# A change to a kernel

A Trainium2 kernel in raw Bass. Each change is traced through the code before it is run; then its result is given, and at the end why.

## The inputs

From the reference program:

~~~python
D_MODEL = 1024
BATCH = 1
SEQ = 512
DEPTH = 2
N_MEM = 256
RMS_EPS = 1e-6
N_SUBNORMS = 6
ML_HEADS = 4
ML_QK_DIM = D_MODEL // 2 // ML_HEADS
ML_V_DIM = D_MODEL // ML_HEADS
ML_CHUNK = 64
ML_GATE_CAP = 15.0
ML_IN_WIDTH = 2 * ML_HEADS * ML_QK_DIM + 2 * D_MODEL + 2 * ML_HEADS
SB_HEADS = 16
SB_HEAD_DIM = D_MODEL // SB_HEADS
SB_BLOCK = 128
XA_HEADS = 4
XA_HEAD_DIM = D_MODEL // XA_HEADS
D_FF = -(-8 * D_MODEL // (3 * 256)) * 256
N_ML_LAYERS = (DEPTH + 1) // 2
N_SB_LAYERS = DEPTH // 2
DEPTH_2 = 1
N_META = 16
HGRN_HEAD_V = 128
HGRN_WIDTH = D_MODEL // 2
HGRN_HEADS = HGRN_WIDTH // HGRN_HEAD_V
HGRN_EXPAND = 128
HGRN_KDIM = HGRN_HEADS * HGRN_EXPAND
CHUNK = 64
POOL_WINDOWS = (2, 4, 8, 16)
POOL_GROUPS = len(POOL_WINDOWS)
POOL_WIDTH = D_MODEL // 2
POOL_GROUP_DIM = POOL_WIDTH // POOL_GROUPS
D_FF_2 = 2816
CONV_WIDTH = 3
EPS = 1e-6
LOG_FLOOR = 1e-30
SPLITS = (HGRN_KDIM, HGRN_KDIM, HGRN_WIDTH, HGRN_WIDTH, POOL_WIDTH, D_MODEL, D_MODEL)
def setup_inputs(seed=0):
    out = dict(first_inputs(seed))
    for name, value in second_inputs(seed + 1).items():
        if name != "x":
            out[name + "_2"] = value
    return out
def setup_inputs(seed=0):
    import zlib
    import numpy as np
    out = dict(_drawn_inputs(seed))
    spreads = {}
    factors = {'ml_head_gain': 2.762,
     'meta_tokens_2': 2.862,
     'mix_norm_post_2': 3.044,
     'hgrn_out_norm_2': 5.481,
     'pool_scale_2': 4.024,
     'ffn_norm_post_2': 3.34,
     'ffn_conv_b_2': 8.0}
    for name, (base, spread) in spreads.items():
        noise = np.random.default_rng([zlib.crc32(name.encode()), seed]).standard_normal(out[name].shape)
        drawn = base * np.exp(spread * noise) if base else spread * noise
        out[name] = __import__('jax').numpy.asarray(drawn.astype(out[name].dtype))
    for name, factor in factors.items():
        out[name] = (out[name] * factor).astype(out[name].dtype)
    return out
~~~

## The kernel

This version passes the check below. Parts that the changes do not touch are left out, as marked.

~~~python
from contextlib import ExitStack
import numpy as np
import concourse.bass as bass
from concourse import mybir
from concourse.alu_op_type import AluOpType as ALU
F32 = mybir.dt.float32
F32R = mybir.dt.float32r
I32 = mybir.dt.int32
ACT = mybir.ActivationFunctionType
AX = mybir.AxisListType
P = 128
D = 1024
DT = D // P
S = 512
# ... lines 15 to 29 left out
RING = 6
LAND = 6
# ... lines 32 to 40 left out
HALF_VEC = {"hg_out": 0, "pool_scale": 1, "lower": 2}
# ... lines 42 to 51 left out
class Signal:
    def __init__(self, sem):
        self.sem, self.n = sem, 0
    def up(self, by=1):
        self.n += by
        return self.sem, by
    def now(self):
        return self.sem, self.n
    def at(self, n):
        return self.sem, n
class Map:
    def __init__(self, nc):
        self.nc = nc
        self.at = -(-nc.sbuf_base // 64) * 64
    def place(self, name, shape, dt=F32, over=None):
        size = 4 * int(np.prod(shape[1:]))
        at = self.at if over is None else over
        if over is None:
# ... lines 70 to 74 left out
for _n, _w in (("ident", P), ("ones", P), ("neg_suffix", P), ("causal", P), ("sel", ML_H * P), ("reset", N),
# ... lines 76 to 81 left out
def shape_constants():
# ... lines 83 to 87 left out
    put("neg_suffix", np.where(s >= t, -1.0, 0.0))
# ... lines 89 to 93 left out
    for n, b in enumerate(LEVELS):
# ... lines 95 to 109 left out
SPAN = 1280
SB_PS, SB_AT = (1024, 128, 512, 0), (768, 128, 512, 0)
SB_PART = ((0, 768), (768, 1280))
# ... lines 113 to 124 left out
    at, before = 0, []
# ... lines 126 to 137 left out
def build(nc, units, xT, memT, vecs_d, gates_w, gates_b, pool_w, conv_d, consts_d, masks_d, out):
    assert units.shape[0] == UNITS
    ctx = ExitStack()
    with ctx:
# ... lines 142 to 144 left out
        sem = lambda name: Signal(ctx.enter_context(nc.semaphore(name)))
# ... lines 146 to 175 left out
        ps = ctx.enter_context(nc.psum_tensor("ps", [P, 8, 512], F32))
# ... lines 177 to 185 left out
        def halves(name, at, *shape):
            assert at + int(np.prod(shape)) <= ARENA
            v = sb(name, [P, *shape], F32R, over=arena_at + 4 * at)
            return v[(slice(None),) * (1 + len(shape))]
# ... lines 190 to 207 left out
        zeros_like = lambda w: zrow[:, 0:1].broadcast_to([P, w])
        ones_row = lambda n: const("ones")[0:n, 0:1].broadcast_to([n, S])
        flat = ps[:, :, :].rearrange("p b n -> p (b n)")
        ml_qT, ml_kT, ml_og = area(0, 4, S), area(2048, 4, S), area(8192, 8, S)
        ml_v = area(12288, 4, D)
        M_bc, floor_bc = area(16384, 4, S), area(18432, 4, S)
        gw, gb = area(20480, DT, 36), area(20480 + DT * 36, 4)
        sel_all = area(20480 + DT * 36 + 4, ML_H * P)
        gw_hi, gw_lo = (halves(f"gw{n}", 21504 + n * DT * 36, DT, 36) for n in range(2))
        rows = tmp
        ig, lf = rows[0:4, 0, 0:S], rows[0:4, 1, 0:S]
        w1, w2 = rows[0:4, 2, 0:S], rows[0:4, 3, 0:S]
        floor_rows = rows[32:36, 3, 0:S]
        ml_w = area(4096, 2, SPAN)
        ml_h = area(22528, 4, S)
        den = [acc[:, 0:S], rstd_y[:, 0:S]]
        y_mix = area(0, 8, S)
        mem_in = area(4096, DT, MEM)
        m_hi, m_lo = halves("m_hi", 6144, DT, MEM), halves("m_lo", 8192, DT, MEM)
        rstd_m, m_sum, m_sq = tmp[:, 3, 0:MEM], tmp[:, 2, 0:MEM], tmp[:, 0:2, 0:MEM]
        xa_k_hi, xa_v_hi, xa_q_hi = (halves(*a_) for a_ in (("xa_k_hi", 10240, DT, MEM), ("xa_v_hi", 12288, 2, D), ("xa_q_hi", 14336, 8, S)))
        xa_k_lo, xa_v_lo, xa_q_lo = (halves(*a_) for a_ in (("xa_k_lo", 18432, DT, MEM), ("xa_v_lo", 20480, 2, D), ("xa_q_lo", 6144, 8, S)))
        xa_kT, xa_v, xa_qT = area(18432, DT, MEM), area(20480, 2, D), area(6144, 8, S)
        Pn, pT_hi, pT_lo = area(4096, 8, MEM), halves("xa_pT_hi", 0, 4, S), halves("xa_pT_lo", 2048, 4, S)
        mx, sm = tmp[:, 0, 0:8], tmp[:, 1, 0:8]
        sb_qT, sb_kT = area(0, 8, S), area(4096, 8, S)
# ... lines 234 to 240 stand in the diff
        q_tile, k_tile = (lambda i: sb_q_lo[:, i, :]), (lambda i: sb_k_lo[:, i, :])
        u_tiles = lambda k: [u_hi[:, k, XS], u_lo[:, k, XS]]
        UNSTACKED = 2
        STACKED = {0: split_hi[0:4], 1: split_hi[4:8], 3: u_tiles(6) + u_tiles(7), 4: split_hi[0:4], 5: split_hi[4:8],
                   6: [q_tile(0), k_tile(0), q_tile(1), k_tile(1)], 7: [q_tile(2), k_tile(2), q_tile(3), k_tile(3)]}
        KEYS_LO = {i: STACKED[i][3] if i < 2 else u_tiles(5)[(i + 1) % 2] for i in STACKED}
        SPLITS_BEFORE = {0: 4, 1: 4, 2: 6, 3: 8, 4: 10, 5: 12, 6: 14, 7: 16}
# ... lines 248 to 254 stand in the diff
        b_hi, b_lo = halves("b_hi", 2 * HN, DT, N), halves("b_lo", 4 * HN, DT, N)
        proj = area(0, 20, N)
        f, vp, q_hg, iT, g_hg = (proj[:, 4 * n:4 * n + 4, :] for n in range(5))
        mix_dst = lambda o: (f, q_hg, iT, vp, g_hg)[o // 4][:, o % 4, :] if o < 20 else gate_ahead(o - 20)
        flat_hn = lambda n: area(n * HN, HN)
        kT_hg, aT_hg, low_f = area(5 * HN, 4, N), area(6 * HN, 4, N), area(6 * HN, HN)
        work = 7 * HN
        masks = area(work, len(LEVELS), P).bitcast(I32)
        late = ARENA - N - 4 * META - 4 * P
        reset, inv = area(late, N), area(late + N, 4, META)
        pool_w_sb = area(late + N + 4 * META, 4, P)
        bufs, _a = {}, work + 896
        for name, size in (("e0", 1024), ("e1", 1024), ("a0", 1024), ("a1", 1024), ("sc", 1024), ("state", 512),
                           ("i_tok", 512), ("k_tok", 512)):
            bufs[name] = area(_a, size)
            _a += size
        o_hg = sq[:, :, :].rearrange("p a n -> p (a n)")[:, 0:1024]
        ee, ac = [bufs["e0"], bufs["e1"]], [bufs["a0"], bufs["a1"]]
        sc, state, i_tok, k_tok = (bufs[n] for n in ("sc", "state", "i_tok", "k_tok"))
        lb, lb1, gam = small[:, 0, :], small[:, 1, :], small[:, 2, :]
        decay_all = small[:, 2:4, :].rearrange("p a b -> p (a b)")
        low = vecs[:, len(VEC) * DT + 4 * HALF_VEC["lower"]:len(VEC) * DT + 4 * HALF_VEC["lower"] + 4]
        sg = area(7 * HN, 16, N)
        gate_ahead = lambda o: (area(_a, N), area(_a + N, N), acc, rstd_y)[o]
        assert _a + 2 * N <= late
        y_mix2 = area(2 * DT * N, DT, N)
        landed = [sem(f"unit_landed{j}") for j in range(LAND)]
        unit_hi, unit_lo, unit_done = sem("unit_hi"), sem("unit_lo"), sem("unit_multiplied")
        x_loaded = [sem(f"x_loaded{n}") for n in range(DT // 2)]
        vecs_loaded, consts_loaded, gates_loaded, mem_loaded, mix_loaded, stored = (
            sem(n) for n in ("vecs_loaded", "consts_loaded", "gates_loaded", "mem_loaded", "mix_loaded", "out_stored"))
        full = [sem(f"bank{b}_full") for b in range(8)]
        emptied = [sem(f"bank{b}_emptied") for b in range(8)]
        act_own, dve_own, pool_own = sem("act_own"), sem("dve_own"), sem("pool_own")
        eps_set = sem("eps_set")
        x_new, u_hi_at, u_lo_at, x_sq, x_sum, rstd_at = (sem(n) for n in ("x_new", "u_hi", "u_lo", "x_squared", "x_summed", "rstd"))
        y_sum, rstd_y_at, y_sq = sem("y_summed"), sem("rstd_y"), sem("y_squared")
        mem_hi_at, mem_lo_at, mem_sq_at, mem_sum_at, rstd_m_at = (sem(n) for n in ("mem_hi", "mem_lo", "mem_squared", "mem_summed", "rstd_mem"))
        o_hi_at, o_lo_at = sem("mixed_hi"), sem("mixed_lo")
        ml_gate_v, ml_gate_s, ml_gw_hi, ml_gw_lo = (sem(n) for n in ("ml_gate_dve", "ml_gate_act", "ml_gw_hi", "ml_gw_lo"))
        ml_og_at, ml_arg, ml_exp, ml_s, ml_sq, ml_r, ml_scaled = (
            sem(n) for n in ("ml_og", "ml_args", "ml_decays", "ml_weights", "ml_num_squared", "ml_h_rstd", "ml_h_scaled"))
# ... lines 297 to 303 stand in the diff
        hg_qk, hg_i, hg_arg, hg_eA, hg_eB, hg_k, hg_q, hg_sc, hg_it, hg_kt, hg_st, hg_ke, hg_o, hg_osq, hg_r, hg_end = (
            sem(n) for n in ("hg_qk", "hg_i", "hg_args", "hg_exp_k", "hg_exp_q", "hg_keys", "hg_queries", "hg_scores", "hg_i_tok",
                             "hg_k_tok", "hg_state", "hg_ends", "hg_o", "hg_o_squared", "hg_rstd", "hg_normed"))
        sg_at, z_at, b_hi_at, b_lo_at, gate_scaled = (sem(n) for n in ("sg", "z", "branch_hi", "branch_lo", "gate_scaled"))
        holder = {}
        ready_at, emptied_at, emptied_by, banks_at = {}, {}, {}, {}
        def holds(name, banks, ready):
            s = emptied[banks[0]]
            s.n += 1
            ready_at[name], emptied_at[name], emptied_by[name], banks_at[name] = ready, (s.sem, s.n), (s.sem, 1), banks
            for b in banks:
                holder[b] = emptied_at[name]
        def u_rhs(k, c0, c1):
            return u_hi[:, k, c0:c1], u_lo[:, k, c0:c1]
        def xo_rhs(k, c0, c1):
            return xa_q_hi[:, k, c0 - META:c1 - META], xa_q_lo[:, k, c0 - META:c1 - META]
        def m_rhs(k, c0, c1):
            return m_hi[:, k, c0:c1], m_lo[:, k, c0:c1]
        def hid_rhs(k, c0, c1):
            return hid_hi[:, k, c0:c1], hid_lo[:, k, c0:c1]
        def hid_cols(k, c0, c1):
            return hid_rhs(k, c0 - META, c1 - META)
        def b_rhs(k, c0, c1):
            return b_hi[:, k, c0:c1], b_lo[:, k, c0:c1]
        def u_tok(k, b):
            cols = slice(META + b * P, META + (b + 1) * P)
            return u_hi[:, k, cols], u_lo[:, k, cols]
        def m_tok(k, b):
# ... lines 332 to 338 left out
        def tensor_engine():
# ... lines 340 to 348 left out
            def tile(u, q, k, rhs, parts, banks, first, last, at=0):
                await_weights(u, q // (UT // 2))
                hi = w_hi[:, u % RING, q * P:(q + 1) * P]
                lo = w_lo[:, u % LAND, q * P:(q + 1) * P]
                for h, (w, which) in enumerate(((hi, 0), (hi, 1), (lo, 0))):
# ... lines 354 to 357 left out
            def output(name, o, outs, rhs, parts, banks, arrive=None):
                await_empty(banks)
                tiles = outs[o]
                for n, (uj, q, k) in enumerate(tiles):
# ... lines 362 to 367 left out
            def outputs(name, outs, rhs, parts, banks_of, first=0, last=None):
                for o in range(first, len(outs) if last is None else last):
                    output(name, o, outs, rhs, parts, banks_of(o))
            def mean(name, sum_, parts, bank):
                for b, (c0, c1) in enumerate(parts):
# ... lines 373 to 375 left out
            def last_outputs(p, name, outs, rhs, banks_of, other_bank):
                first = DT - LAST[p]
                for h, (c0, c1) in enumerate(Y_HALVES[p]):
                    for o in range(first, DT):
# ... lines 380 to 382 left out
                        for n, (uj, q, k) in enumerate(tiles):
# ... lines 384 to 394 left out
            def half_head(n, name, banks_of, abreast, part_of=None):
# ... lines 396 to 401 left out
                def half_tile(o, h, k):
                    part, bank, at = place(o, h)
                    if k == 0 and (h == 0 or at == 0):
                        await_empty([bank])
                    return tile(UNIT[name] + o, k, k, u_rhs, [part], [bank], k == 0, k == UT - 1, at)
# ... lines 407 to 440 left out
            def by_token(name, u_, n_blocks, between=(), bank=None):
                between, bank = dict(between), bank or (lambda g, b: n_blocks * g + b)
                for g in range(2):
                    for b in range(n_blocks):
                        await_empty([bank(g, b)])
                    for j in range(4):
                        u = UNIT[name] + 4 * g + j
                        for kk in range(2):
                            await_weights(u, kk)
                            k, cols = 2 * j + kk, slice(kk * 4 * P, (kk + 1) * 4 * P)
                            for b in range(n_blocks):
                                u_h, u_l = u_(k, b)
                                for n, (a_, w_) in enumerate(((u_h, w_hi[:, u % RING]), (u_l, w_hi[:, u % RING]), (u_h, w_lo[:, u % LAND]))):
# ... lines 454 to 470 left out
            def mlstm():
# ... lines 472 to 479 left out
                for k in range(DT):
                    for n, (g_, u_) in enumerate(((gw_hi, u_hi), (gw_hi, u_lo), (gw_lo, u_hi))):
# ... lines 482 to 503 left out
                def scores(h):
                    B0 = 3 * (h % 2)
                    await_empty([B0, B0 + 1, B0 + 2])
                    for b in range(4):
                        a0 = 512 * B0 + AT[b]
                        ins = pe.matmul(flat[:, a0:a0 + S - b * P], ml_kT[:, h, b * P:(b + 1) * P], ml_qT[:, h, b * P:S],
                                        start=b != 3, stop=b != 1, skip_group_check=True)
                    ins.then_inc(*full[B0].up())
                    holds(("ml_s", h), [B0, B0 + 1, B0 + 2], full[B0].now())
                def weighted(h, n, lhs):
                    B0 = 3 * (h % 2)
                    for b in range(4):
                        ins = pe.matmul(ps[:, B0 + n, b * P:S], lhs(b), ml_w[:, h % 2, AT[b]:AT[b] + S - b * P],
                                        start=b == 0, stop=b == 3, skip_group_check=True)
# ... lines 518 to 536 left out
                scores(0)
                scores(1)
                for h in range(ML_H):
                    denominator(h)
                    if 1 <= h < ML_H - 1:
                        scores(h + 1)
# ... lines 543 to 559 left out
            def attend_memory(l):
# ... lines 561 to 580 left out
                def scores(h):
                    B0 = 2
                    pe.wait_ge(*xa_q_lo_at.at(8 * l + 2 * h + 2))
                    pe.wait_ge(*xa_kv_lo_at.at(8 * l + 4))
                    await_empty([B0, B0 + 1])
                    for b in range(4):
                        at = 0
                        for n in range(2):
                            o, cols = 2 * h + n, slice(b * P, (b + 1) * P)
                            for q_, k_ in ((xa_q_hi, xa_k_hi), (xa_q_hi, xa_k_lo), (xa_q_lo, xa_k_hi)):
                                ins = pe.matmul(ps[:, B0 + b // 2, (b % 2) * MEM:(b % 2 + 1) * MEM], q_[:, o, cols], k_[:, o, :],
                                                start=at == 0, stop=at == 5)
                                at += 1
                    ins.then_inc(*full[B0].up())
                    holds(("xa_s", l, h), [B0, B0 + 1], full[B0].now())
# ... lines 596 to 630 left out
                scores(0)
                queries(3, 4)
                turned(0)
                scores(1)
# ... lines 635 to 637 left out
                scores(2)
# ... lines 639 to 643 left out
                scores(3)
# ... lines 645 to 675 left out
            def stick_breaking():
# ... lines 677 to 679 left out
                outputs("sb_q", SQUARE, u_rhs, ONE, wide, 5)
                outputs("sb_k", SQUARE, u_rhs, ONE, lambda o: wide(o + 2))
                columns("sb", rstd[:, XS], 4, 0)
                def z(h, i):
                    if i == UNSTACKED:
                        R, q_hi, k_hi = slice(64 * h, 64 * h + 64), u_hi[:, 4, XS], u_lo[:, 4, XS]
                        products = ((k_hi, q_hi), (k_hi, q_tile(i)), (k_tile(i), q_hi))
                        if h == 0:
                            pe.wait_ge(*sb_split.at(SPLITS_BEFORE[i]))
                    else:
                        qh0, k0, qh1, ql1 = STACKED[i]
                        R, k_ = slice(0, P), (k0, k_tile(i))[h]
                        products = ((k_, (qh0, qh1)[h]), (k_, (q_tile(i), ql1)[h]))
                        if h == 0:
                            pe.wait_ge(*sb_stacked.at(16 * STACKS_BEFORE[i]))
                    for n, blocks in enumerate(((3, 1, 2), (0,))):
                        if i:
                            pe.wait_ge(*(sb_a0, sb_a)[n].at(2 * (i - 1) + h + 1))
                        for b in blocks:
                            for at, (k_, q_) in enumerate(products):
                                pe.matmul(block(h, b), k_[R, b * P:(b + 1) * P], q_[R, b * P:S],
                                          start=b != 1 and at == 0, stop=False, skip_group_check=True)
                        for b in ((1, 2), (0,))[n]:
                            cols = 2 * P if b == 1 else P
                            at = 3 * 512 * h + SB_PS[3 if b == 1 else b]
                            ins = pe.matmul(flat[:, at:at + cols], ident_r, sb_fill[:, 0:cols], start=False, stop=False, skip_group_check=True)
                        ins.then_inc(*full[3 * h].up())
# ... lines 707 to 725 stand in the diff
                def mixed(o, k0, k1):
                    await_empty(four(o))
                    for k in range(k0, k1):
                        pe.wait_ge(*o_lo_at.at(8 + k + 1))
                        ins = tile(UNIT["sb_out"] + o, k, k, u_rhs, ONE, four(o), k == 0, k == UT - 1)
                    if k1 == UT:
                        ins.then_inc(*unit_done.up())
                        holds(("sb_out", o), four(o), unit_done.at(UNIT["sb_out"] + o + 1))
                def times_v(i):
                    pe.wait_ge(*sb_a.at(2 * i + 2))
                    if i >= 2:
                        pe.wait_ge(*o_lo_at.at(8 + i - 1))
                    for b in range(4):
                        for h in range(2):
                            ins = pe.matmul(ps[64 * h:64 * h + 64, 6 + i % 2, b * P:S], sb_v[:, b, i * P + 64 * h:i * P + 64 * h + 64],
                                            aT_of(h, i)[:, SB_AT[b]:SB_AT[b] + S - b * P], start=b == 0, stop=b == 3, skip_group_check=True)
                    ins.then_inc(*full[6 + i % 2].up())
                    ready_at["sb_av", i] = full[6 + i % 2].now()
                def first_scores():
                    await_empty([0, 1, 2])
                    pe.wait_ge(*sb_c.at(1))
                    z(0, 0)
                by_token("sb_v", u_tok, 4, [((3, 1), first_scores)], lambda g, b: 4 - g + b)
                sums(0, 0)
                await_empty([3, 4, 5])
                z(1, 0)
                await_empty([6, 7])
                busy(7, ident_r, sb_fill, 5)
                for i in range(SB_H // 2):
# ... lines 755 to 761 left out
                    if not more:
                        pe.wait_ge(*sb_a.at(2 * i + 1))
# ... lines 764 to 859 left out
            def mix():
# ... lines 861 to 869 left out
                for o in range(GATES_AHEAD, 16):
# ... lines 871 to 873 left out
                    if o in (5, 8, 11, 14):
# ... lines 875 to 877 left out
                        for b, (c0, c1) in enumerate(GATE_PARTS):
# ... lines 879 to 898 left out
        def scalar_engine():
# ... lines 900 to 907 left out
            def rsqrt_mean(name, parts, width, dst, raised, last=None):
                for b, (c0, c1) in enumerate(parts):
# ... lines 910 to 915 left out
                act.activation(dst[:, a:z] if last is None else last, dst[:, a:z], ACT.Exp, scale=-0.5).then_inc(*raised.up())
# ... lines 917 to 936 left out
            def out_and_norm(p, name, outs, y, y_parts, following, steps=None):
# ... lines 938 to 974 left out
                for k in range(DT):
                    if k in HI_BEFORE_SQUARE[n]:
                        hi_to(UNIT[following] + 5 + HI_BEFORE_SQUARE[n].index(k))
                    if n == 6 and k in UNSCALED_BEFORE_SQUARE:
                        for o, part in UNSCALED_BEFORE_SQUARE[k]:
                            unscaled(o, part)
                    square_step(n, k)
            def unscaled(o, part):
                act.wait_ge(*ready_at["mix_in", o])
                (c0, c1), b = TWO[part], banks_at["mix_in", o][part]
                ins = act.activation(mix_dst(o)[:, c0:c1], ps[:, b, 0:c1 - c0], ACT.Copy)
                if part:
# ... lines 987 to 1219 left out
            def stick_breaking():
# ... lines 1221 to 1225 left out
                for n, (name, by) in enumerate((("ones", -1.0), ("neg_suffix", 1.0), ("ident", 1.0))):
                    act.activation(sums_c[:, n * P:(n + 1) * P], const(name), ACT.Copy, scale=by)
                for n in range(3):
                    ins = act.activation(sb_fill[:, n * P:(n + 1) * P], const("neg_suffix"), ACT.Copy, scale=1e30 if n < 2 else 0.0)
                ins.then_inc(*sb_c.up())
                own_at = {}
                def part(h, n):
                    return sp_[:, h, SB_PART[n][0]:SB_PART[n][1]]
                def absolute(h, i, n):
# ... lines 1235 to 1237 left out
                    act.activation(part(h, n), scores(h, n), ACT.Abs).then_inc(*act_own.up())
                    own_at["abs", h, n] = act_own.now()
                def exponential(h, i, n):
                    act.wait_ge(*own_at["abs", h, n])
                    act.activation(part(h, n), part(h, n), ACT.Exp, scale=-1.0).then_inc(*act_own.up())
                    own_at["exp", h, n] = act_own.now()
                def log1p(h, i, n):
                    act.wait_ge(*own_at["exp", h, n])
                    act.activation(part(h, n), part(h, n), ACT.Ln, bias=1.0).then_inc(*sb_ab.up())
                def weights(h, i, n):
                    at, (a, z_) = 2 * i + h, SB_PART[n]
# ... lines 1249 to 1252 left out
                    act.activation(aT_of(h, i)[:, a:z_], scores(h, n), ACT.Exp).then_inc(*(sb_a0, sb_a)[n].up())
# ... lines 1254 to 1309 left out
            def hgrn(n_pass, nt, T, c0):
# ... lines 1311 to 1321 left out
                for n, B in enumerate(levels):
                    e_, hb = ee[n % 2], B // 2
                    own = by_head(e_).rearrange("p h (n b) -> p h n b", b=B)
                    act.wait_ge(*hg_arg.at(before + n_pass + n + 1))
                    act.activation(own[:, :, :, 0:hb], own[:, :, :, 0:hb], ACT.Exp, scale=-1.0).then_inc(*hg_eA.up())
                    act.activation(own[:, :, :, hb:B], own[:, :, :, hb:B], ACT.Exp).then_inc(*hg_eB.up())
# ... lines 1328 to 1423 left out
        def vector_engine():
            def own():
                dve.wait_ge(*dve_own.now())
            def low_step(n, k, h=0):
# ... lines 1428 to 1430 left out
                dve.scalar_tensor_tensor(u_lo[:, k, a:z], x[:, k, a:z], col(gain, k), u_hi[:, k, a:z].bitcast(F32),
                                         ALU.mult, ALU.subtract).then_inc(*u_lo_at.up())
            def add(p, y, k, h=0):
# ... lines 1434 to 1447 left out
                dve.scalar_tensor_tensor(addend, y_, col(POST[p], k), r, ALU.mult, ALU.mult).then_inc(*dve_own.up())
                own()
                dve.tensor_tensor(x[:, k, c0:c1], x[:, k, c0:c1], addend, ALU.add).then_inc(*x_new.up())
            def square_sums(n):
                c0, c1 = PRE[n][1][0][0], N
                for k in range(1, DT):
# ... lines 1454 to 1460 left out
                    dve.tensor_tensor(sum_, sum_, s_, ALU.add).then_inc(*x_sum.up())
            def out_and_norm(p, name, y, a, w, following=True):
                first, n = DT - LAST[p], p + 1
                dve.memset(acc[:, :], 0.0).then_inc(*dve_own.up())
                def square(o, ready, c0, c1):
                    dve.wait_ge(*ready)
                    dve.tensor_tensor(sq[:, o % 2, c0:c1], y[:, o, c0 - a:c1 - a], y[:, o, c0 - a:c1 - a], ALU.mult).then_inc(*dve_own.up())
                    own()
# ... lines 1469 to 1472 left out
                def added_up(o, c0, c1):
                    dve.tensor_tensor(acc[:, c0:c1], acc[:, c0:c1], sq[:, o % 2, c0:c1], ALU.add).then_inc(*y_sum.up())
# ... lines 1475 to 1479 left out
                for h in range(2):
                    for k in range(DT):
                        add(p, y, k, h)
# ... lines 1483 to 1492 left out
            def scaled(name, o, dst, parts, scale=None):
                dve.wait_ge(*ready_at[name, o])
                for (c0, c1), b in zip(parts, banks_at[name, o]):
                    w0 = c0 - parts[0][0]
                    v, p_ = dst[:, w0:w0 + c1 - c0], ps[:, b, 0:c1 - c0]
                    if scale is None:
# ... lines 1499 to 1512 left out
            def y_out(p, name, y, a, w, after=lambda o: None):
                dve.memset(acc[:, :], 0.0).then_inc(*dve_own.up())
                for o in range(DT):
                    dve.wait_ge(*emptied_at[name, o])
                    dve.tensor_tensor(sq[:, o % 2, 0:w], y[:, o, :], y[:, o, :], ALU.mult).then_inc(*dve_own.up())
                    own()
                    dve.tensor_tensor(acc[:, a:a + w], acc[:, a:a + w], sq[:, o % 2, 0:w], ALU.add).then_inc(*y_sum.up())
                    dve.wait_ge(*y_sum.now())
                    after(o)
            def mlstm():
                dve.memset(eps[:, :], EPS).then_inc(*eps_set.up())
                dve.memset(zrow[:, :], 0.0).then_inc(*dve_own.up())
# ... lines 1525 to 1532 left out
                dve.tensor_tensor(gw_lo, gw, gw_hi.bitcast(F32), ALU.subtract).then_inc(*ml_gw_lo.up())
# ... lines 1534 to 1539 left out
                for o in range(DT):
                    scaled("ml_og", o, ml_og[:, o, :], ONE)
                    if o == 0:
                        dve.wait_ge(*ready_at["ml_gates"])
                        dve.tensor_tensor(ig, ps[0:4, 4, :], rstd[0:4, XS], ALU.mult).then_inc(*dve_own.up())
                        dve.tensor_tensor(rows[32:36, 1, 0:S], ps[32:36, 4, :], rstd[32:36, XS], ALU.mult).then_inc(*emptied_by["ml_gates"])
                    if o == 1:
                        own()
                        dve.tensor_scalar(ig, ig, gb[0:4, 0:1], 1.0 / GATE_CAP, ALU.add, ALU.mult).then_inc(*ml_gate_v.up())
                    if o == 2:
                        dve.wait_ge(*ml_gate_s.at(2))
                        dve.tensor_scalar(ig, ig, GATE_CAP, None, ALU.mult).then_inc(*dve_own.up())
                    if o == 3:
                        dve.tensor_scalar(lf, lf, gb[0:4, 1:2], 1.0 / GATE_CAP, ALU.add, ALU.mult).then_inc(*ml_gate_v.up())
# ... lines 1554 to 1556 left out
                def arguments(h):
                    if h >= 2:
                        dve.wait_ge(*ready_at["ml_num", h - 2])
                    for b in range(4):
                        ins = dve.scalar_tensor_tensor(ml_w[:, h % 2, AT[b]:AT[b] + S - b * P], M_bc[:, h, b * P:S], uT[:, b, h:h + 1],
                                                       zeros_like(S - b * P), ALU.subtract, ALU.max)
                    ins.then_inc(*ml_arg.up())
                for j in range(8):
                    if j == 1:
                        dve.wait_ge(*ml_gate_s.at(6))
                        dve.wait_ge(*ml_gate_v.now())
                        dve.scalar_tensor_tensor(lf, lf, 0.0, w1, ALU.min, ALU.subtract).then_inc(*ml_gate_v.up())
                    if j == 2:
                        dve.wait_ge(*ml_gate_v.now())
                        dve.tensor_tensor_scan(w2, ones_row(4), lf, 0.0, ALU.mult, ALU.add).then_inc(*ml_gate_v.up())
                        dve.wait_ge(*ml_gate_v.now())
                        own()
                        dve.tensor_tensor(ig, ig, w2, ALU.subtract).then_inc(*ml_gate_v.up())
                    if j == 3:
# ... lines 1576 to 1578 left out
                        dve.tensor_tensor(w2, w2, w1, ALU.add).then_inc(*ml_gate_v.up())
# ... lines 1580 to 1592 left out
                def weights(h):
# ... lines 1594 to 1596 left out
                    dve.tensor_tensor(w, flat[:, 512 * 3 * (h % 2):512 * 3 * (h % 2) + SPAN], w, ALU.mult).then_inc(*emptied_by["ml_s", h])
# ... lines 1598 to 1602 left out
                def floor(h):
# ... lines 1604 to 1606 left out
                    dve.tensor_tensor(den[h % 2], den[h % 2], floor_bc[:, h, :], ALU.max).then_inc(*dve_own.up())
# ... lines 1608 to 1614 left out
                def mean_square(h):
                    d = den[h % 2]
                    dve.wait_ge(*ready_at["ml_ss", h])
                    own()
                    dve.scalar_tensor_tensor(d, ps[:, 6 + h % 2, :], 1.0 / ML_DV, d, ALU.mult, ALU.add).then_inc(*emptied_by["ml_ss", h])
# ... lines 1620 to 1625 left out
                def lowers(h):
                    for n in range(2):
                        kk = 2 * h + n
                        dve.wait_ge(*o_hi_at.at(kk + 1))
                        dve.tensor_tensor(u_lo[:, kk, XS], ml_h[:, 2 * (h % 2) + n, :], u_hi[:, kk, XS].bitcast(F32), ALU.subtract).then_inc(*o_lo_at.up())
# ... lines 1631 to 1647 left out
            def memory_steps(l, o):
# ... lines 1649 to 1651 left out
                for k_ in [k - 1] * (k > 0) + [k] + [k + 1] * (k == DT - 2):
                    dve.wait_ge(*mem_hi_at.at(8 * l + k_ + 1))
                    dve.scalar_tensor_tensor(m_lo[:, k_, :], mem_in[:, k_, :], col("mem", k_), m_hi[:, k_, :].bitcast(F32),
                                             ALU.mult, ALU.subtract).then_inc(*mem_lo_at.up())
            def attend_memory(l):
                n, p = 3 * l + 1, 3 * l
                scale = XA_D ** -0.5
                def x_step(k):
                    add(p, y_mix, k)
# ... lines 1661 to 1664 left out
                    if k:
# ... lines 1666 to 1668 left out
                        dve.tensor_tensor(acc[:, XS], acc[:, XS], ps[:, SQ_BANK[n] + k % 2, 0:S], ALU.add).then_inc(*x_sum.up())
# ... lines 1670 to 1676 left out
                for j in range(8):
# ... lines 1678 to 1684 left out
                    if j == 3:
                        for pair in range(4):
                            o2 = slice(2 * pair, 2 * pair + 2)
                            dve.wait_ge(*xa_kv_hi_at.at(8 * l + pair + 1))
                            dve.tensor_tensor(xa_k_lo[:, o2, :], xa_kT[:, o2, :], xa_k_hi[:, o2, :].bitcast(F32),
                                              ALU.subtract).then_inc(*xa_kv_lo_at.up())
                dve.wait_ge(*rstd_at.at(n + 1))
                def queries(o):
                    scaled(f"xa_q{l}", o, xa_qT[:, o, :], ONE)
                    dve.wait_ge(*xa_q_hi_at.at(8 * l + o + 1))
                    dve.tensor_tensor(xa_q_lo[:, o, :], xa_qT[:, o, :], xa_q_hi[:, o, :].bitcast(F32), ALU.subtract).then_inc(*xa_q_lo_at.up())
                def values_low(n):
                    b, c = n % 2, slice(n // 2 * S, (n // 2 + 1) * S)
                    dve.wait_ge(*xa_kv_hi_at.at(8 * l + 4 + n + 1))
                    dve.tensor_tensor(xa_v_lo[:, b, c], xa_v[:, b, c], xa_v_hi[:, b, c].bitcast(F32), ALU.subtract).then_inc(*xa_kv_lo_at.up())
                def maximum(h):
# ... lines 1701 to 1705 left out
                    dve.tensor_reduce(m_, ps[:, B0:B0 + 2, :].rearrange("p c (b n) -> p (c b) n", n=MEM), AX.X, ALU.max).then_inc(*dve_own.up())
                    own()
                    dve.tensor_scalar(m_, m_, -scale, None, ALU.mult).then_inc(*xa_max.up())
                def normed(h):
# ... lines 1710 to 1712 left out
                    dve.reciprocal(s_, s_).then_inc(*dve_own.up())
                    own()
                    dve.tensor_tensor(P_, P_, s_.rearrange("p (b o) -> p b o", o=1).broadcast_to([P, 4, MEM]), ALU.mult).then_inc(*xa_p.up())
                def weights_low(h):
                    for n_ in range(2):
                        at = 2 * (h % 2) + n_
                        dve.wait_ge(*xa_pT_at.at(8 * l + 2 * h + n_ + 1))
                        dve.tensor_tensor(pT_lo[:, at, :], ps[:, 4 + n_, :], pT_hi[:, at, :].bitcast(F32),
                                          ALU.subtract).then_inc(*emptied_by["xa_pT", l, h, n_])
                def out_lo(h):
                    for n_ in range(2):
                        dve.wait_ge(*o_hi_at.at(8 + 16 * l + 2 * h + n_ + 1))
                        dve.tensor_tensor(xa_q_lo[:, 2 * h + n_, :], ps[:, 6 + n_, :], xa_q_hi[:, 2 * h + n_, :].bitcast(F32),
                                          ALU.subtract).then_inc(*emptied_by["xa_o", l, h, n_])
# ... lines 1727 to 1752 left out
            def ffn(i):
# ... lines 1754 to 1756 left out
                for o in range(2 * FT):
# ... lines 1758 to 1765 left out
                    elif o % 2 == 0:
# ... lines 1767 to 1774 left out
                        dve.tensor_scalar(c, lag(0), tap(2), tap(3), ALU.mult, ALU.add).then_inc(*dve_own.up())
                        own()
                        dve.scalar_tensor_tensor(c, lag(1), tap(1), c, ALU.mult, ALU.add).then_inc(*dve_own.up())
                        own()
                        dve.scalar_tensor_tensor(c, lag(2), tap(0), c, ALU.mult, ALU.add).then_inc(*conv_at.up())
                    else:
                        dve.tensor_tensor(w, bank, rs, ALU.mult).then_inc(*emptied_by[name, o])
                        dve.wait_ge(*emptied_at[name, o])
                        dve.wait_ge(*silu_at.at(FT * i + f_ + 1))
                        dve.tensor_tensor(w, w, g_ if i < 2 else sq[:, f_ % 2, 0:S], ALU.mult).then_inc(*hid_at.up())
                        dve.wait_ge(*hid_hi_at.at(FT * i + f_ + 1))
                        dve.tensor_tensor(hid_lo[:, f_, :], w, hid_hi[:, f_, :].bitcast(F32), ALU.subtract).then_inc(*hid_lo_at.up())
                out_and_norm(p, f"down{i}", y_ffn, META, S, i < 2)
            def stick_breaking():
                def split(v, hi, lo):
                    dve.tensor_copy(hi, v).then_inc(*dve_own.up())
                    own()
                    dve.tensor_tensor(lo, v, hi.bitcast(F32), ALU.subtract).then_inc(*sb_split.up())
                dve.wait_ge(*rstd_at.at(4))
                dve.wait_ge(*x_new.at(added(2, DT - 1, 1)))
                dve.wait_ge(*x_sum.at(summed(3, 7)))
                for o in range(DT):
                    scaled("sb_q", o, sb_qT[:, o, :], ONE, SB_D ** -0.5)
                    if o < 2:
                        dve.wait_ge(*emptied_at["sb_q", o])
                        split(sb_qT[:, o, :], STACKED[o][0], q_tile(o))
                for o in range(DT):
                    scaled("sb_k", o, sb_kT[:, o, :], ONE)
                    if o < 2:
                        dve.wait_ge(*emptied_at["sb_k", o])
# ... lines 1805 to 1836 stand in the diff
                for b in (0, 2):
                    tokens("sb_v", b, 0, sb_v)
                softplus(0, 0)
                for b in (0, 2):
                    tokens("sb_v", b, 1, sb_v)
                def split_pair(i):
                    free = {4: 0, 5: 1, 6: 1, 7: 3}.get(i)
                    if free is not None:
                        dve.wait_ge(*ready_at["sb_z", 2 * free + 1, 1])
                    if i >= 5:
                        dve.wait_ge(*sb_stacked.at(16 * STACKS_BEFORE[i - 2]))
                    if i == UNSTACKED:
                        split(sb_qT[:, i, :], u_hi[:, 4, XS], q_tile(i))
                        split(sb_kT[:, i, :], u_lo[:, 4, XS], k_tile(i))
                    else:
                        split(sb_qT[:, i, :], STACKED[i][0], q_tile(i))
                        split(sb_kT[:, i, :], STACKED[i][1], KEYS_LO[i])
                dve.wait_ge(*emptied_at["sb_q", DT - 1])
                dve.wait_ge(*emptied_at["sb_k", DT - 1])
                for b in range(4):
                    dve.wait_ge(*ready_at["sb_v", 1, b])
                for i in range(SB_H // 2):
                    softplus(1, i)
                    if i + 1 < SB_H // 2:
                        softplus(0, i + 1)
                    if i:
                        out_lo(i - 1)
# ... lines 1864 to 1867 left out
            def hgrn(n_pass, nt, T, c0, first):
# ... lines 1869 to 1878 left out
                if n_pass == 0:
                    own()
# ... lines 1881 to 1888 left out
                def level_args(n):
# ... lines 1890 to 1895 left out
                    dve.tensor_tensor(blk(by_head(e_)), blk(b_), blk(b_)[:, :, :, hb - 1:hb].broadcast_to([P, HG_H, W // B, B]),
                                      ALU.subtract).then_inc(*hg_arg.up())
                level_args(0)
                for n, B in enumerate(levels):
# ... lines 1900 to 1918 left out
                dve.tensor_tensor(by_tile(ee[0]), last.broadcast_to([P, HG_H, nt, T]), tile4(b_), ALU.subtract).then_inc(*hg_arg.up())
# ... lines 1920 to 1924 left out
                for c in range(nt):
# ... lines 1926 to 1929 left out
                    for h in range(HG_H):
# ... lines 1931 to 1933 left out
                        else:
                            dve.scalar_tensor_tensor(state[:, hs], state[:, hs], decay_all[:, dc:dc + 1], ps[:, c, hs], ALU.mult, ALU.add).then_inc(*hg_st.up())
# ... lines 1936 to 1941 left out
            def mix():
                dve.tensor_tensor(gam, low, low, ALU.subtract).then_inc(*mix_gam.up())
                dve.wait_ge(*mix_exp.at(1))
                dve.reciprocal(lb, gam).then_inc(*dve_own.up())
                own()
                dve.tensor_tensor(gam, gam, lb, ALU.mult).then_inc(*dve_own.up())
                own()
                dve.tensor_tensor(lb, gam, gam, ALU.subtract).then_inc(*dve_own.up())
                own()
                dve.tensor_scalar(lb, lb, 0.0, 1.0, ALU.max, ALU.min).then_inc(*dve_own.up())
                own()
                dve.tensor_scalar(lb1, lb, -1.0, 1.0, ALU.mult, ALU.add).then_inc(*dve_own.up())
                own()
                dve.wait_ge(*rstd_at.at(7))
                def pool_sums(gi, width):
                    src, d, n = vp[:, gi, :], 1, 0
                    dve.wait_ge(*mix_scaled.at(2))
                    while d < width:
                        dst = sq[:, n % 2, :]
                        own()
                        dve.tensor_copy(dst[:, 0:d], src[:, 0:d])
                        dve.tensor_tensor(dst[:, d:N], src[:, d:N], src[:, 0:N - d], ALU.add).then_inc(*dve_own.up())
                        src, d, n = dst, 2 * d, n + 1
                def pool_means(gi, width):
                    src = sq[:, gi_buf(gi), :]
                    own()
                    dve.tensor_tensor(src[:, 0:META], src[:, 0:META], inv[:, gi, :], ALU.mult)
                    dve.tensor_scalar(src[:, META:N], src[:, META:N], 1.0 / width, None, ALU.mult).then_inc(*dve_own.up())
                    own()
                    dve.tensor_tensor(src, src, vp[:, gi, :], ALU.subtract).then_inc(*mix_pool.up())
                def pool_out(gi):
                    dve.wait_ge(*ready_at["pool", gi])
                    for b, (c0, c1) in enumerate(GATE_PARTS):
                        ins = dve.tensor_scalar(vp[:, gi, c0:c1], ps[:, 6 + b, 0:c1 - c0], half_col("pool_scale", gi), None, ALU.mult)
                    ins.then_inc(*emptied_by["pool", gi])
                for o in range(FIRST_FILLER):
# ... lines 1978 to 1982 left out
                    if o == 5:
# ... lines 1984 to 1986 left out
                        ins.then_inc(*dve_own.up())
                    if o == 6:
                        dve.wait_ge(*mix_sig.at(2))
                        for h in range(HG_H):
                            ins = dve.tensor_scalar(f[:, h, :], f[:, h, :], lb1[:, h:h + 1], lb[:, h:h + 1], ALU.mult, ALU.add)
                        ins.then_inc(*dve_own.up())
                    if o == 7:
                        own()
# ... lines 1995 to 2000 left out
                    if o == 9:
                        dve.wait_ge(*mix_log.at(2))
                        dve.tensor_tensor(flat_hn(0), flat_hn(0), low_f, ALU.add).then_inc(*dve_own.up())
                    if o in (10, 11):
                        own()
                        dve.wait_ge(*mix_loaded.at(48))
                        for h in (2 * o - 20, 2 * o - 19):
                            ins = dve.tensor_tensor_scan(f[:, h, :], reset, f[:, h, :], 0.0, ALU.mult, ALU.add)
                        ins.then_inc(*dve_own.up())
# ... lines 2010 to 2012 left out
                def branch_lo(k):
                    src = aT_hg[:, k, :] if k < 4 else vp[:, k - 4, :]
                    dve.wait_ge(*b_hi_at.at(k + 1))
                    dve.tensor_tensor(b_lo[:, k, G0:], src[:, G0:], b_hi[:, k, G0:].bitcast(F32), ALU.subtract).then_inc(*b_lo_at.up())
# ... lines 2017 to 2047 left out
                for o in range(16):
# ... lines 2049 to 2059 left out
                    if br:
                        dve.tensor_tensor(zt[:, G0:], zt[:, G0:], sq[:, 0, G0:], ALU.add).then_inc(*z_at.up())
                        dve.wait_ge(*o_hi_at.at(32 + k + 1))
                        dve.tensor_tensor(u_lo[:, k, G0:], zt[:, G0:], u_hi[:, k, G0:].bitcast(F32), ALU.subtract).then_inc(*o_lo_at.up())
# ... lines 2064 to 2072 left out
        def gpsimd_engine():
            def lo_to(n):
                while unit_lo.n < 2 * min(n, UNITS):
                    u = unit_lo.n // 2
                    pool.wait_ge(*unit_hi.at(u + 1))
                    for half in (slice(0, UT * P // 2), slice(UT * P // 2, UT * P)):
                        pool.tensor_tensor(w_lo[:, u % LAND, half], w_land[:, u % LAND, half], w_hi[:, u % RING, half].bitcast(F32),
                                           ALU.subtract).then_inc(*unit_lo.up())
            def memory_sums(l, name):
                for o in range(3, 7):
                    lo_to(UNIT[name] + o + LEAD + 1)
                    for k in (2 * o - 6, 2 * o - 5):
                        if k:
# ... lines 2086 to 2088 left out
                            pool.tensor_tensor(m_sum, m_sum, m_sq[:, k % 2, :], ALU.add).then_inc(*mem_sum_at.up())
            def hgrn(n_pass, nt, T, c0):
# ... lines 2091 to 2096 left out
                for n, B in enumerate(levels):
# ... lines 2098 to 2117 left out
        def sync_engine():
# ... lines 2119 to 2130 left out
            def stack(i, stage):
# ... lines 2132 to 2137 left out
                moves = (first, then, lows, low) if kl is ql1 else (first + lows, then + low)
                for to, from_ in moves[stage]:
                    sp.dma_start(to.bitcast(F32), from_.bitcast(F32)).then_inc(*sb_stacked.up(16))
            for u in range(EARLY, UNITS):
                unit_in(u)
                early = u - UNIT["sb_v"] - 2
                if 0 <= early < 4:
                    if early == 0:
                        sp.wait_ge(*sb_split.at(SPLITS_BEFORE[1]))
                    else:
                        sp.wait_ge(*sb_stacked.now())
                    stack(0, early)
                    stack(1, early)
                if u == UNIT["sb_out"] + LAND - 1:
                    for i in range(3, SB_H // 2):
                        sp.wait_ge(*sb_split.at(SPLITS_BEFORE[i]))
                        for stage in range(2):
                            sp.wait_ge(*sb_stacked.now())
                            stack(i, stage)
            for h, (c0, c1) in enumerate(Y_HALVES[7]):
# ... lines 2158 to 2170 left out
def pack(*tile_lists):
    flat = [t for ts in tile_lists for t in ts]
    blank = np.zeros((P, P), np.float32)
    flat = [blank if t is None else t for t in flat]
# ... lines 2175 to 2234 left out
~~~

## The check

Each version is built for the chip and then run in the instruction-level simulator with its race detector on. The run must end, and the outputs must be finite and agree with the reference within bounds. A version can fail by a data race, a semaphore race, a deadlock, NaN or inf, wrong values, a read of memory that it has not written, or a refusal by the build. The simulator fills memory that was never written with NaN and refuses most reads of bytes that still belong to an earlier tile. The race detector takes semaphore waits and drains, with what follows from them, as order. Queue order serves between TensorE's matmuls and transposes, except in the row-tile case below; on another engine it does not order a compute instruction's write after an earlier compute instruction's read, whatever the distance. It also counts as data races, when nothing orders them, two engines on one PSUM bank and 32-partition quadrant, reads included; two matmuls from different row tiles of one tiling mode into one bank and quadrant; and two Pool instructions in which different Q7 cores both read or both write the same 16 partitions, the cores being counted from each operand's start partition. A wait on an engine's compute instruction covers its earlier compute instructions. Most reads of SBUF or PSUM bytes last written under another tensor's name are refused, padding included.

## Change 1, to the kernel above

~~~diff
--- before.py
+++ after.py
@@ -234,7 +234,6 @@
         sb_v = area(12288, 4, D)
         sp_ = area(16384, 2, SPAN)
         aT_of = lambda h, i: area((18944, 10752)[i % 2] if h == 0 else 20224, SPAN)
-        sp_hi, sp_lo = halves("sp_hi", 8192, 2, SPAN), halves("sp_lo", 16384, 2, SPAN)
         sb_q_lo, sb_k_lo = halves("sb_q_lo", 0, 8, S), halves("sb_k_lo", 4096, 8, S)
         split_rows = sb("sb_split", [P, 3, N], F32R, over=split_at)
         split_hi = [split_rows[:, n, 0:S] for n in range(3)] + [halves(f"sb_split{n}", 21504 + n * S, S) for n in range(5)]
@@ -248,7 +247,8 @@
         STACKS_BEFORE = {0: 18, 1: 18, 3: 27, 4: 36, 5: 45, 6: 54, 7: 63}
         sb_fill = halves("sb_fill", 24064, 3 * P)
         sums_c = sb("sums_c", [P, 4 * P], F32R, over=acc_at)
-        neg_ones, neg_suffix, ident_r = (sums_c[:, n * P:(n + 1) * P] for n in range(3))
+        neg_ones, neg_suffix = (sums_c[:, n * P:(n + 1) * P].bitcast(F32) for n in range(2))
+        ident_r = sums_c[:, 2 * P:3 * P]
         scores = lambda h, part: flat[:, 3 * 512 * h + SB_PS_PART[part][0]:3 * 512 * h + SB_PS_PART[part][1]]
         block = lambda h, b, skip=0: flat[:, 3 * 512 * h + SB_PS[b] + skip:3 * 512 * h + SB_PS[b] + S - b * P]
         HN = HG_H * N
@@ -297,7 +297,7 @@
         xa_max, xa_p, xa_pT_at = (sem(n) for n in ("xa_max", "xa_weights", "xa_wT_hi"))
         xa_q_hi_at, xa_q_lo_at, xa_kv_hi_at, xa_kv_lo_at = (sem(n) for n in ("xa_q_hi", "xa_q_lo", "xa_kv_hi", "xa_kv_lo"))
         hid_at, silu_at, hid_hi_at, hid_lo_at, conv_at = (sem(n) for n in ("hid", "gate_act", "hid_hi", "hid_lo", "gate_conv"))
-        sb_split, sb_stacked, sb_c, sb_ab, sb_lo_at, sb_a0, sb_a = (
+        sb_split, sb_stacked, sb_c, sb_ab, sb_sp, sb_a0, sb_a = (
             sem(n) for n in ("sb_split", "sb_stacked", "sb_consts", "sb_log1p", "sb_lo", "sb_weights0", "sb_weights"))
         mix_gam, mix_exp, mix_sig, mix_clip, mix_log, mix_pool, mix_g, mix_scaled, mix_gated = (
             sem(n) for n in ("mix_bound", "mix_exp", "mix_sigmoid", "mix_clipped", "mix_logs", "mix_pooled", "mix_g", "mix_scaled", "mix_gated"))
@@ -707,19 +707,17 @@
                         ready_at["sb_z", 2 * i + h, n] = full[3 * h].now()
                 def sums(h, i):
                     at = 2 * i + h
-                    pe.wait_ge(*sb_lo_at.at(2 * at + 1))
+                    pe.wait_ge(*sb_sp.at(2 * at + 1))
                     for b in (3, 2, 1, 0):
                         if b == 0 and at == 1:
-                            pe.wait_ge(*sb_lo_at.at(2 * at + 2))
+                            pe.wait_ge(*sb_sp.at(2 * at + 2))
                         for j in range(3, b, -1):
-                            for part in (sp_hi, sp_lo):
-                                pe.matmul(block(h, b, (j - b) * P), neg_ones, part[:, h, SB_AT[j]:SB_AT[j] + S - j * P],
-                                          start=False, stop=False, skip_group_check=True)
+                            pe.matmul(block(h, b, (j - b) * P), neg_ones, sp_[:, h, SB_AT[j]:SB_AT[j] + S - j * P],
+                                      start=False, stop=False, skip_group_check=True)
                         if b == 0:
-                            pe.wait_ge(*sb_lo_at.at(2 * at + 2))
-                        for part in (sp_hi, sp_lo):
-                            ins = pe.matmul(block(h, b), neg_suffix, part[:, h, SB_AT[b]:SB_AT[b] + S - b * P],
-                                            start=False, stop=part is sp_lo, skip_group_check=True)
+                            pe.wait_ge(*sb_sp.at(2 * at + 2))
+                        ins = pe.matmul(block(h, b), neg_suffix, sp_[:, h, SB_AT[b]:SB_AT[b] + S - b * P],
+                                        start=False, stop=True, skip_group_check=True)
                         if b < 2:
                             ins.then_inc(*full[3 * h + 1].up())
                             ready_at["sb_sums", at, 1 - b] = full[3 * h + 1].now()
@@ -1805,32 +1803,10 @@
                         split(sb_kT[:, o, :], STACKED[o][1], KEYS_LO[o])
                 rstd_columns("sb", 4)
                 def softplus(h, i):
-                    def chunk(n):
-                        a, z_ = SB_PART[n]
-                        return [t[:, h, a:z_] for t in (sp_, sp_hi, sp_lo)]
-                    def value(n):
-                        v = chunk(n)[0]
+                    for n, (a, z_) in enumerate(SB_PART):
+                        v = sp_[:, h, a:z_]
                         dve.wait_ge(*sb_ab.at(2 * (2 * i + h) + n + 1))
-                        dve.scalar_tensor_tensor(v, scores(h, n), 0.0, v, ALU.max, ALU.add).then_inc(*dve_own.up())
-                    def upper(n):
-                        own()
-                        dve.tensor_copy(chunk(n)[1], chunk(n)[0]).then_inc(*dve_own.up())
-                    def lower(n):
-                        v, hi, lo = chunk(n)
-                        dve.tensor_tensor(lo, v, hi.bitcast(F32), ALU.subtract).then_inc(*sb_lo_at.up())
-                    value(0)
-                    upper(0)
-                    if i or not h:
-                        value(1)
-                        own()
-                        lower(0)
-                    else:
-                        own()
-                        lower(0)
-                        value(1)
-                    upper(1)
-                    own()
-                    lower(1)
+                        dve.scalar_tensor_tensor(v, scores(h, n), 0.0, v, ALU.max, ALU.add).then_inc(*sb_sp.up())
                 def out_lo(i):
                     dve.wait_ge(*o_hi_at.at(16 + i + 1))
                     dve.tensor_tensor(u_lo[:, i, XS], ps[:, 6 + i % 2, :], u_hi[:, i, XS].bitcast(F32), ALU.subtract).then_inc(*o_lo_at.up())
~~~

### Trace

1. The diff, hunk by hunk.
   - Hunk 1 drops `sp_hi` (arena 8192..10752) and `sp_lo` (arena 16384..18944, the same bytes as `sp_`).
   - Hunk 2 makes `neg_ones` and `neg_suffix` F32 bitcast views of `sums_c`; `ident_r` stays F32R.
   - Hunk 3 renames the semaphore `sb_lo_at` to `sb_sp`.
   - Hunk 4 makes `sums(h, i)` use one fp32 matmul per product on `sp_` instead of two on hi/lo, and moves its waits to `sb_sp`. It touches banks 3h to 3h+2.
   - Hunk 5 cuts `softplus` to two `scalar_tensor_tensor` instructions, each raising `sb_sp`. The copy, the subtraction and their `own()` waits go.

2. Hunk 1: who writes `sp_` before the matmul reads it? ACT's `absolute`, `exponential` and `log1p` write `part(h, n)`, a slice of `sp_`. DVE then rewrites the same slice in place, and all of it goes through `area`. For h=1 the slice is 16384+1280 to 18944, and `aT_of` begins at 18944, so the two do not overlap. The name and bytes agree.

3. Hunk 2: are the operands legal? `sums_c` is written by ACT with -1, 0 or 1, which F32R should hold exactly. A bitcast keeps the tensor name. Both operands of the changed matmuls are F32, as in `weighted` of the mLSTM, where `ml_w` and the arena views are F32. The widest product is block 0, with 512 columns at 1024..1536, one whole bank. PE's `sb_c` wait in `first_scores` covers the writes of `sums_c`. No refusal is visible here.

4. Hunk 3: do the semaphore counts match? `sb_sp` is raised twice per `softplus`. If the order of `at = 2*i + h` is 0, 1, 2, ..., then value n of `at` brings the count to 2*at+n+1. The printed calls are softplus(0,0), then softplus(1,0), softplus(0,1), and so on, so the order is `at` = 0, 1, 2, 3. PE waits for 2*at+1 and 2*at+2, which are reached at 1,2 / 3,4 / 5,6, and at 31,32 for the last `at` = 15. Only DVE raises it. No deadlock follows from the counts.

5. Bank layout, from `SB_PS = (1024, 128, 512, 0)`, relative to 3*512*h: block 3 is 0..128 and block 1 is 128..512, both in bank 3h. Block 2 is 512..768, in bank 3h+1. Block 0 is 1024..1536, in bank 3h+2. In `sp_`, `SB_AT` puts blocks 3, 1 and 2 in 0..768 (part 0) and block 0 in 768..1280 (part 1). So part 0 corresponds to banks 3h and 3h+1, and part 1 to bank 3h+2. The value of `SB_PS_PART` is on left-out lines, but the part widths and `SB_PS` fit this.

6. Hunk 4 for `at` = 0. PE waits `sb_sp` >= 1.
   - b=3: one `neg_suffix` product into block 3, reading `sp_` 0..128.
   - b=2: `neg_ones` with j=3 into block 2, then `neg_suffix`.
   - b=1: j=3 and j=2, then `neg_suffix`.
   - All of these read part 0 and write banks 0 and 1, which value(0) has finished reading once the count is 1.
   - b=0: the guard `if b == 0 and at == 1` is false, so j = 3, 2, 1 go into `block(0, 0, j*P)`, which is bank 2, with no further wait. Only then comes `pe.wait_ge(*sb_sp.at(2))`.

7. Question: has DVE finished reading bank 2 when those three matmuls write it? DVE reads it in `dve.scalar_tensor_tensor(v, scores(h, n), 0.0, v, ALU.max, ALU.add)` with n=1. That instruction waits `sb_ab` >= 2 and raises `sb_sp` to 2. The count of 1 comes from n=0, the instruction before it, and says nothing about n=1.

8. What ordered this before? For `i or not h`, the old code issued `value(0)`, `upper(0)`, `value(1)`, `own()`, `lower(0)`. The first raise of `sb_lo_at` came from `lower(0)`, after an `own()` that waited for `value(1)`. A count of 2*at+1 therefore already meant that part 1 of the scores had been read. Only `at` = 1 (h=1, i=0) took the other branch, with `lower(0)` before `value(1)`, and that is why PE has the extra wait for `at == 1`. The new `softplus` gives every `at` the early raise, while the extra wait still covers only `at` = 1.

9. Could another wait order it for `at` = 0? PE runs `by_token("sb_v", ...)` and then `sums(0, 0)`. The second group of `by_token` awaits banks 3 to 6, emptied by the first group's tokens or by earlier holders. On DVE the first-group `tokens("sb_v", b, 0, sb_v)` precede `softplus(0, 0)`, and the second-group ones follow it, so a wait on first-group emptying does not cover value(1). Lines 454 to 470 of `by_token` are left out; nothing printed there depends on `softplus`. `at` = 1 is closed by its extra wait.

10. A middle trip, `at` = 4 (h=0, i=2): PE waits `sb_sp` >= 5, and value(1) raises it to 6. The j products for b=0 again write bank 2 at 5. The last, `at` = 15, waits 31 and writes bank 5 before 32. Lines 755 to 761 and 764 onward may hold further waits, but trip 0 does not rest on them.

11. What does the overlap amount to? PE accumulates into bank 2 across all 128 partitions while DVE may still read the same columns. The Trainium skill's PSUM page says a TensorE write and a VectorE read on one bank and quadrant collide and are not arbitrated. It is also a write after an unordered read of the same bytes: a late DVE read would take scores that already hold partial sums, so the values could change too. The race detector works from ordering, so it flags this whatever the timing.

12. Remaining places: the reuse of `sp_` by ACT for the next pair. `z(h, i+1)` follows `sums(h, i)` on PE, where the skill's TensorE page states that matmuls complete in program order. The start of `absolute` is left out, but the reuse existed with `sp_lo` on the same bytes. The two DVE instructions of one `softplus` touch disjoint slices.

13. Weighing: operands, names and counts hold. The one fault is the early `sb_sp` count, which lets PE write bank 3h+2 before DVE's n=1 read is ordered, from the first `sums(0, 0)` on. It is unordered on every schedule and precedes any output comparison. The forecast is a data race on PSUM.

Verdict before the run: it fails with a data race (chance of passing: 4 in 100).

### Result

The version failed with a data race.

~~~text
PsumBankConflict: PSUM bank conflict (core 0): PE WRITE(ps) and the earlier DVE READ(ps) both use PSUM bank 2, partitions 0-31, and nothing orders them: the earlier instruction is DVE instruction #504 and engine PE is only synchronized with DVE instructions through #503.
Prior Instruction I-18331 : DVE TensorScalarPtr wait:S[sb_log1p]>=2 out=[dt.float32@arena_68_set+17152:[[24640, 128], [1, 512]]] in=[dt.float32@ps_set+1024:[[4096, 128], [1, 512]], 0, dt.float32@arena_68_set+17152:[[24640, 128], [1, 512]]] op0=AluOpType.max reverse0=False op1=AluOpType.add reverse1=False apply_transpose=False is_tensor_scalar_addr=False is_scalar_tensor_tensor=True is_tensor_tensor_scan=False negate_second_output=False  update:S[sb_lo]++1
Current Instruction I-4940 :  PE Matmult out=[dt.float32@ps_set+1408:[[4096, 128], [1, 128]]] in=[dt.float32@arena_68_set+16384:[[24640, 128], [1, 128]], dt.float32@sums_c_92_set:[[512, 128], [1, 128]]] start_tensor_calc=False stop_tensor_calc=False tile_size=(128, 128) tile_position=(0, 0) 
~~~

## Trying a fix

Steps 6 to 8 found this. PE's `out` at 1408 is `block(0, 0, 3 * P)`, bank 2. DVE #504, waiting `sb_log1p` >= 2 and reading 1024..1536, is the n=1 value; count 1 covers only #503. The second count must precede the block-0 j products for every `at`.

~~~diff
--- before.py
+++ after.py
@@ -710,11 +710,9 @@
                     pe.wait_ge(*sb_sp.at(2 * at + 1))
                     for b in (3, 2, 1, 0):
-                        if b == 0 and at == 1:
+                        if b == 0:
                             pe.wait_ge(*sb_sp.at(2 * at + 2))
                         for j in range(3, b, -1):
                             pe.matmul(block(h, b, (j - b) * P), neg_ones, sp_[:, h, SB_AT[j]:SB_AT[j] + S - j * P],
                                       start=False, stop=False, skip_group_check=True)
-                        if b == 0:
-                            pe.wait_ge(*sb_sp.at(2 * at + 2))
                         ins = pe.matmul(block(h, b), neg_suffix, sp_[:, h, SB_AT[b]:SB_AT[b] + S - b * P],
                                         start=False, stop=True, skip_group_check=True)
~~~

Count 2*at+2 now precedes every write to bank 3h+2, for both heads. ACT's earlier reads there are covered through `sb_ab`. PE already needed that count before the last product and raises nothing between the old and new places of the wait, so no deadlock is added. Banks 3h and 3h+1 still need only 2*at+1. The remaining risk is a second fault in left-out ACT lines or in the numbers. Chance of passing: 88 in 100.

The patched version passed the check.

The run confirms that no race, deadlock or wrong value remains in the simulator; the patched version was not run on a chip. The patch cures the fault and keeps the whole fp32 change. The forecast's "every write to bank 3h+2" is false: `z` writes the same scores there earlier, and of these writes for one `at` the count precedes only those of `sums`.

## Why change 1 failed

The rule is in the skill's PSUM page: a TensorE write and a VectorE read on one bank and quadrant must be ordered. Before the change, `lower(0)`, which raised the first count, came after `value(1)` and its `own()` for every `at` but 1, and the guard served that one. That page has the chip raising an error and returning wrong data when they overlap. Whether they would overlap in time on a chip was not tested.

The trace in hindsight. The forecast was right. Steps 7 and 8 decided it.

Step 10 is false in "PE waits `sb_sp` >= 5, and value(1) raises it to 6": for `at` = 4 the wait is 2*4+1 = 9 and value(1) gives 10. Step 2 is false in "`aT_of` begins at 18944": for h=0 and odd i it begins at 10752 and ends at 12032, still clear of `sp_`.

Steps 5, 9, 10 and 12 leaned partly on left-out lines. The result settles step 9's doubt: no other wait orders the pair at `at` = 0. The patched version also bears out steps 3 and 4, since the fp32 operands and the counts stand in it unchanged.

To carry over. When a staged chain behind a semaphore is cut to fewer instructions, recount what its first increment proves for each PSUM bank, and check whether a special-case wait (here `at == 1`) now has to hold for every trip.
